# A change to a kernel

A Trainium2 kernel in raw Bass. Each change is traced through the code before it is run; then its result is given, and at the end why.

## The inputs

From the reference program:

~~~python
D_MODEL = 1024
BATCH = 1
SEQ = 512
DEPTH = 2
HEAD_DIM = 64
D_MIX = D_MODEL
DN_HEADS = 6
DN_WIDTH = DN_HEADS * HEAD_DIM
FX_HEADS = 6
FX_WIDTH = FX_HEADS * HEAD_DIM
POOL_GROUPS = 4
POOL_WIDTH = D_MIX - DN_WIDTH - FX_WIDTH
POOL_GROUP_DIM = POOL_WIDTH // POOL_GROUPS
POOL_WINDOWS = (2, 4, 8, 16)
CONV_WIDTH = 4
DN_CHUNK = 64
FX_BLOCK = 128
D_FF = 2816
N_EXPERTS = 8
TOP_K = 2
D_FF_EXPERT = 1536
N_DENSE = (DEPTH + 1) // 2
N_MOE = DEPTH // 2
EPS = 1e-6
N_IN = 4 * DN_WIDTH + 2 * DN_HEADS + 3 * FX_WIDTH + FX_HEADS + POOL_WIDTH
F32 = jnp.float32
DEPTH_2 = 1
CHUNK = 64
N_MEM = 256
A_HEADS = 8
A_HEAD_DIM = 64
A_WIDTH = A_HEADS * A_HEAD_DIM
DECAY_LORA = 64
AAA_LORA = 64
GATE_LORA = 128
LNX_EPS = 64e-5
B_BLOCKS = 8
B_WIDTH = 512
B_BLOCK_DIM = B_WIDTH // B_BLOCKS
B_CONV = 4
LRU_C = 8.0
X_HEADS = 4
X_HEAD_DIM = D_MODEL // X_HEADS
FFN_CONV = 3
NORM_EPS = 1e-6
RWKV_COLS = 3 * A_WIDTH + DECAY_LORA + AAA_LORA + GATE_LORA
_drawn_inputs = setup_inputs
def setup_inputs(seed=0):
    out = dict(first_inputs(seed))
    for name, value in second_inputs(seed + 1).items():
        if name != "x":
            out[name + "_2"] = value
    return out
def setup_inputs(seed=0):
    import zlib
    import numpy as np
    out = dict(_drawn_inputs(seed))
    spreads = {}
    factors = {'fx_qnorm': 3.849,
     'fx_knorm': 3.444,
     'b_in_2': 2.725,
     'k_k_2': 8.0,
     'k_a_2': 3.254,
     'lnx_g_2': 4.09,
     'lnx_b_2': 8.0,
     'conv_b_b_2': 3.892,
     'b_rg_a_2': 8.0,
     'b_rg_x_2': 8.0,
     'norm_x_g_2': 8.0,
     'norm_mem_g_2': 7.849,
     'ffn_conv_b_2': 33.618,
     'norm_ffn_g_2': 8.0}
    for name, (base, spread) in spreads.items():
        noise = np.random.default_rng([zlib.crc32(name.encode()), seed]).standard_normal(out[name].shape)
        drawn = base * np.exp(spread * noise) if base else spread * noise
        out[name] = __import__('jax').numpy.asarray(drawn.astype(out[name].dtype))
    for name, factor in factors.items():
        out[name] = (out[name] * factor).astype(out[name].dtype)
    return out
~~~

## The kernel

This version passes the check below. Parts that the changes do not touch are left out, as marked.

~~~python
import math
from contextlib import ExitStack
import concourse.bass as bass
from concourse import mybir
F32 = mybir.dt.float32
F32R = mybir.dt.float32r
ALU = mybir.AluOpType
ACT = mybir.ActivationFunctionType
AX = mybir.AxisListType
P = 128
T = 512
D = 1024
DT = D // P
TT = T // P
HD = 64
CH = 64
NCH = T // CH
# ... lines 18 to 20 left out
EARLY, EARLY_AT = DT // 2 * 3 * P, 223_200
# ... lines 22 to 31 left out
def turn_identity(m, pe, out, n):
    for _ in range(n):
        pe.transpose(out, m.ident[:, :], m.ident[:, :])
# ... lines 35 to 38 left out
    def sb(self, name, shape, dt=F32):
        self.tensors += 1
        return self.enter_context(self.nc.sbuf_tensor(f"{self.what}_{self.tensors}_{name}", shape, dt))
    def banks(self):
        return self.m.all_banks
    def sem(self, name):
        s = self.m.free_sems.pop() if self.m.free_sems else self.nc.alloc_semaphore(f"{name}_{self.what}_{len(self.sems)}")
        self.sems.append(s)
        return s
# ... lines 48 to 60 left out
        self.root, self.scaled, self.steps, self.opened = root, scaled, steps, opened
# ... lines 62 to 66 left out
        src = ap.rearrange("(k p) -> k p", p=width)
# ... lines 68 to 95 left out
    m.early = Early(m, EARLY_AT)
    m.ident = persist.sb("ident", [P, P])
    m.ones = persist.sb("ones", [P, P])
# ... lines 99 to 101 left out
    m.eps = persist.sb("eps", [P, 1])
# ... lines 103 to 106 left out
    m.act_lo = persist.sb("act_lo", [P, DT, T], F32R)
# ... lines 108 to 111 left out
        ps = ph.banks()
        zeroed, filled, const, masked = ph.sem("zeroed"), ph.sem("filled"), ph.sem("const"), ph.sem("masked")
        x_landed = [ph.sem(f"x_landed{t}") for t in range(TT)]
        turned, copied_even, copied_odd = ph.sem("turned"), ph.sem("copied_even"), ph.sem("copied_odd")
        block = ph.enter_context(nc.Block())
        places, at = [], 0
        for names, src, n, width, twice in params:
# ... lines 119 to 182 left out
    def __init__(self, m, ph, ps, x, gain, hi, lo, n=T, full=None, rstd=None, keep=None):
        self.m, self.x, self.gain, self.hi, self.lo, self.n = m, x, gain, hi, lo, n
# ... lines 185 to 192 left out
                ph.sem(s) for s in ("squared", "added", "added_high", "added_all", "summed", "root"))
# ... lines 194 to 255 left out
        self.tiles, self.hi, self.lo = tiles, hi, lo
        self.rounded, self.done = ph.sem("y_rounded"), ph.sem("y_done")
# ... lines 258 to 292 left out
        self.z, self.logs, self.hi, self.lo = z, logs, hi, lo
        self.rooted, self.scaled, self.rounded, self.done = (ph.sem(f"z_{n}") for n in ("rooted", "scaled", "rounded", "done"))
# ... lines 295 to 297 left out
        act.activation(self.logs, self.logs, ACT.Exp, scale=-0.5).then_inc(self.rooted, 1)
# ... lines 299 to 312 left out
def norm_of(m, gain, hi=None, lo=None, full=None, rstd=None, keep=None):
# ... lines 314 to 320 left out
class Early:
    def __init__(self, m, at):
        self.tile = m.nc.alloc_sbuf_tensor_at("early", [P, EARLY], F32, offset=at)
        self.landed, self.sent = m.nc.alloc_semaphore("early_landed"), 0
    def load(self, sp, sources):
        kt, width, at = sources[0].shape[1], sum(src.shape[2] for src in sources), 0
        for src in sources:
# ... lines 328 to 333 left out
    def __init__(self, groups, nf, load, hi, lo, dve, act=None, kt=DT, n=T, loads=(1, 1), after=None, tiles_a_group=1):
        self.groups, self.nf, self.load, self.hi, self.lo = groups, nf, load, hi, lo
        self.dve, self.act, self.kt, self.n, self.loads = dve, act, kt, n, loads
        self.after, self.tiles_a_group = after, tiles_a_group
        self.taken, self.base, self.begin, self.needs, self.by_rows = None, None, None, None, False
# ... lines 339 to 347 left out
        tiles = self.half(q)
# ... lines 349 to 374 left out
        w_hi = [ph.sb(f"w_hi{s}", [P, slot_size], F32R) for s in range(2)]
        w_lo = [ph.sb(f"w_lo{s}", [P, slot_size], F32R) for s in range(2)]
        ps = ph.banks()
        landed = [[ph.sem(f"landed{s}{q}") for q in range(2)] for s in range(2)]
        first = first and first(ph, ps[:, 7:8])
        rounded, split, full, taken = (ph.sem(s) for s in ("rounded", "split", "full", "taken"))
# ... lines 381 to 392 left out
        at = [[0, 0], [0, 0]]
# ... lines 394 to 418 left out
        parts = [range(0, half_kt), range(half_kt, jobs[0].kt)]
# ... lines 420 to 450 left out
        def walk(eng, split_group, empty, before, then, at_first, after_second, extra, opened=None):
# ... lines 452 to 686 left out
    def act(eng, g, b, n, src=None, func=ACT.Silu):
# ... lines 688 to 725 left out
    m.before = persist.sb("before", [P, CH])
# ... lines 727 to 736 left out
    for base, step, mult in ((0, 1, -HD), (HD - 1, -1, HD)):
# ... lines 738 to 745 left out
    def step(ins):
        nonlocal n
        n += 1
        ins.then_inc(done, 1)
        pool.wait_ge(done, n)
    def keep(view, base, pattern, mult, op=ALU.is_ge, fill=0.0):
        step(pool.affine_select(out=view, in_=view, compare_op=op, fill=fill, base=base, pattern=pattern,
                                channel_multiplier=mult))
# ... lines 754 to 784 left out
        ps = ph.banks()
# ... lines 786 to 978 left out
        ps = ph.banks()
# ... lines 980 to 1098 left out
def turn_part(m, ph, ps, pairs, n=T, banks=8):
    nt = n // P
    tiles = [(src, dst, tile) for src, dst, k in pairs for tile in range(k)]
    turned, kept = ph.sem("turned"), ph.sem("kept")
    def tensor(pe):
        for k, (src, _, tile) in enumerate(tiles):
# ... lines 1105 to 1117 left out
        turn = turn_part(m, ph, ph.banks(), pairs, n)
# ... lines 1119 to 1125 left out
def plain_job(m, w, first, groups, nf, dst, hi=None, lo=None, **more):
# ... lines 1127 to 1134 left out
    return Job(groups, nf, load, hi if hi is not None else m.act_hi, lo if lo is not None else m.act_lo, dve, n=more.get("n", T))
def add_job(m, w, ps, nf=2):
# ... lines 1137 to 1147 left out
HALF = DT // 2
COLS = 3 * P
# ... lines 1150 to 1154 left out
        w_hi = [ph.sb(f"w_hi{s}", [P, HALF, COLS], F32R) for s in range(2)]
        w_lo = [ph.sb(f"w_lo{s}", [P, HALF, COLS], F32R) for s in range(2)]
        ps = ph.banks()
        landed = [ph.sem(f"landed{s}") for s in range(3)]
        norm = first(ph, ps[:, 7:8])
        norm.weights_before = {1: 0, 4: 1}
        rounded, split, full, taken = (ph.sem(s) for s in ("rounded", "split", "full", "taken"))
        part_rounded, part_split = ph.sem("part_rounded"), ph.sem("part_split")
        parts = [slice(0, P), slice(P, COLS)]
# ... lines 1164 to 1168 left out
        bank = lambda g: 4 * (g % 2)
# ... lines 1170 to 1298 left out
def dn_aside(m, ph, ps, taken, l, mix, s, r, fx):
# ... lines 1300 to 1314 left out
    (tap, conv, silu, squared, summed, logged, rooted, normed) = (
        ph.sem(n) for n in ("tap", "conv", "silu", "squared", "summed", "logged", "rooted", "normed"))
    (fsquared, fsummed, flogged, frooted, fnormed) = (
        ph.sem(n) for n in ("fsquared", "fsummed", "flogged", "frooted", "fnormed"))
    g_act, g_dve, rows_done, spread, made, turned, kept = (
        ph.sem(n) for n in ("g_act", "g_dve", "rows_done", "spread", "made", "turned", "kept"))
# ... lines 1321 to 1323 left out
    consts, landed, pooled, p_full, p_kept = (ph.sem(n) for n in ("consts", "landed", "pooled", "p_full", "p_kept"))
# ... lines 1325 to 1377 left out
    def keep(act, n, dst, p, bank=7):
        act.wait_ge(turned, n)
        act.activation(dst[:, :, p * P:(p + 1) * P], ps[:, bank, :].rearrange("p (t n) -> p t n", t=TT), ACT.Copy).then_inc(kept, 1)
    def head_log(act, w, t):
        act.wait_ge(fsummed, 3 * w + t + 1)
        act.activation((fsq_q, fsq_k)[w][:, t, :], ps[:, 3, :], ACT.Ln, scale=(1.0, 1.0 / HD)[w],
                       bias=(eps_q, m.eps)[w][:, 0:1]).then_inc(flogged, 1)
# ... lines 1385 to 1390 left out
    def scalar(act, h):
# ... lines 1392 to 1425 left out
        if h == 8:
            for t in range(6):
                act.wait_ge(summed, t + 1)
                act.activation((sq_q, sq_k)[t // 3][:, t % 3, :], ps[:, 3 + 4 * (t % 2), :], ACT.Ln,
                               bias=m.eps[:, 0:1]).then_inc(logged, 1)
# ... lines 1431 to 1499 left out
    steps = [0]
    def step(dve, ins):
        steps[0] += 1
        ins.then_inc(pooled, 1)
        dve.wait_ge(pooled, steps[0])
    def means(dve, j):
        src, into, other = xp[:, j], spare[:, 0], spare[:, 1]
        for k in range(2 * j + 2):
# ... lines 1508 to 1511 left out
            src, into, other = into, other, into
# ... lines 1513 to 1594 left out
    def turn(pe, src, p, bank=7):
        for t in range(TT):
            last = pe.transpose(ps[:, bank, t * P:(t + 1) * P], src[:, p, t * P:(t + 1) * P], m.ident[:, :])
        last.then_inc(turned, 1)
# ... lines 1599 to 1665 left out
def forget_attention_part(m, ph, ps, r, fx, masked):
    H, PIECES = 6, 6 * TT
    q, k, v, v_tok, o_t, q_even, k_even = fx.q, fx.k, fx.v, fx.v_tok, fx.o, fx.q_even, fx.k_even
    prob, prob_t = (m.nc.alloc_sbuf_tensor_at(m.name(n), [P, DT, T], F32, offset=at) for n, at in (("prob", m.hi_at), ("prob_t", m.lo_at)))
    top, total = ph.sb("top", [P, 2, TT]), ph.sb("total", [P, 2, TT])
    v_turned, v_kept, even_copied, even_own, odd_own, odd_keys = (
        ph.sem(s) for s in ("v_turned", "v_kept", "even_copied", "even_own", "odd_own", "odd_keys"))
    scored, causal, topped, exped, inverse, normed, turned, kept, out_full, out_kept = (
        ph.sem(s) for s in ("scored", "causal", "topped", "exped", "inverse", "normed", "turned", "kept", "out_full", "out_kept"))
# ... lines 1675 to 1802 left out
    part.STEPS = PIECES + LAG + 3
    part.exped, part.kept, part.out_kept, part.PIECES, part.PAIRS = exped, kept, out_kept, PIECES, H // 2
    return part
def dn_core_phase(m, layer, r, fx, ready, then):
    nc = m.nc
    pairs, L = 3, 6
    with Phase(m, "core") as ph:
# ... lines 1810 to 1812 left out
        own = lambda p, k: (x, xt)[k][0:HD, p].rearrange("p k t n -> p (k t n)")
        ps = ph.banks()
# ... lines 1815 to 1817 left out
        low, exped = ph.sem("low"), ph.sem("exped")
# ... lines 1819 to 1823 left out
        weighed, squared, summed, logged, rounded, split = (
# ... lines 1825 to 2067 left out
        def _(dve):
# ... lines 2069 to 2133 left out
            for n, (t, tile) in enumerate(reversed(list(enumerate(ready)))):
                dve.wait_ge(rounded, n + 1)
                dve.tensor_tensor(m.act_lo[:, pairs + t, :], tile, m.act_hi[:, pairs + t, :].bitcast(F32), ALU.subtract).then_inc(split, 1)
# ... lines 2137 to 2147 left out
            dve.wait_ge(squared, pairs)
# ... lines 2149 to 2153 left out
    return [k_major(m.ins["w_in"][l])[:, rows, c:c + n] for c, n in ((2700, 32), (1536, 32), (1542, 32), (2674, 288))]
def first_tile(w, tile=0):
    return [k_major(w)[:, :, tile * P:(tile + 1) * P]]
def mixer(m, l, then, route=None):
# ... lines 2158 to 2165 stand in the diff
        fab = mix.sb("fab", [P, 4, T])
        spread_of = m.nc.alloc_sbuf_tensor_at(m.name("spread_of"), [P, 3, T], F32R, offset=fab_at + T * 4)
        r = Rule()
        r.heads, r.decayed = 6, True
# ... lines 2170 to 2182 left out
            r.last = s.sb("last", [P, 3, NCH])
# ... lines 2184 to 2213 left out
EXPERTS = 8
QUAD = P // 4
SLOTS = P + QUAD
ITEMS = (2 * T + EXPERTS * (SLOTS - 1)) // SLOTS
ITEM_COLS = 16
PICKED = 2 * P
ROUTE_AT = 181_248
class Route:
    EARLY = 6
    GAIN = "norm2_1"
# ... lines 2224 to 2245 stand in the diff
            eng.wait_ge(self.added, k - 1)
# ... lines 2247 to 2270 stand in the diff
        return Part(tensor=lambda pe, j, group, f: None, scalar=scalar, vector=vector, gpsimd=gpsimd)
def route_phase(m, route, x_tok, x_rows, place, lists, table, slots, spare, piece):
    nc = m.nc
    E, N = EXPERTS, ITEM_COLS
    assert ITEMS <= N
    with Phase(m, "route") as ph:
# ... lines 2277 to 2285 stand in the diff
        ints, more_ints = ph.sb("ints", [P, P], mybir.dt.int32), ph.sb("more_ints", [P, 4, QUAD], mybir.dt.int32)
        rows_i, first_i = ph.sb("rows_i", [P, N], mybir.dt.int32), ph.sb("first_i", [P, 1], mybir.dt.int32)
        own_i = ph.sb("own_i", [P, TT, N], mybir.dt.int32)
# ... lines 2289 to 2311 stand in the diff
        def _(pool):
            pool.iota(ints[:, :], [[1, P]], base=1, channel_multiplier=0).then_inc(consts, 1)
            pool.iota(more_ints[:, :, :], [[0, 4], [1, QUAD]], base=P + 1, channel_multiplier=0).then_inc(consts, 1)
            pool.iota(rows_i[:, :], [[1, N]], base=0, channel_multiplier=0).then_inc(consts, 1)
            pool.iota(first_i[:, :], [[0, 1]], base=0, channel_multiplier=1).then_inc(consts, 1)
            pool.iota(own_i[:, :, :], [[P, TT], [0, N]], base=0, channel_multiplier=1).then_inc(consts, 1)
            pool.memset(lower[:, :, :, :], 1.0).then_inc(filled, 1)
            pool.memset(tall[:, :], 0.0).then_inc(filled, 1)
            pool.memset(wide[:, :, :], 0.0).then_inc(filled, 1)
            pool.wait_ge(filled, 3)
            pool.memset(tall[ONE, :], 1.0).then_inc(filled, 1)
            pool.wait_ge(filled, 4)
            pool.affine_select(out=lower[:, :, :, :], in_=lower[:, :, :, :], compare_op=ALU.is_ge, fill=0.0, base=-1,
                               pattern=[[0, TT], [1, E], [-1, E]], channel_multiplier=0).then_inc(filled, 1)
        @block.sync
        def _(sp):
            for t in range(TT):
                sp.wait_ge(kept, 2 * t + 2)
                sp.dma_start(x_rows[t * P:(t + 1) * P, :], x_tok[:, t, :]).then_inc(stored, 16)
# ... lines 2331 to 2359 stand in the diff
                t, half = pieces[n]
                if n >= RING:
                    pe.wait_ge(kept, n - RING + 1)
# ... lines 2363 to 2399 stand in the diff
                                 wide[0:DEEP, :, :].rearrange("p a n -> p (a n)"), start=True, stop=True)
            last.then_inc(made, 1)
            pe.matmul(ps[0:1, 7, 0:N], expert[0:E, :], wide[0:E, 0, :], start=True, stop=True)
            pe.matmul(ps[0:1, 7, N:N + 1], m.ones[0:E, 0:1], tiles[0:E, :], start=True, stop=True).then_inc(made, 1)
        @block.vector
        def _(dve):
            n = 0
            def step(ins):
                nonlocal n
                n += 1
                ins.then_inc(v_done, 1)
# ... lines 2411 to 2424 stand in the diff
            step(dve.tensor_scalar(piece[:, 0:1], spare[:, 0:1], float(QUAD), None, ALU.is_ge))
            for q in (2, 3):
                step(dve.scalar_tensor_tensor(out=piece[:, 0:1], in0=spare[:, 0:1], scalar=float(q * QUAD), in1=piece[:, 0:1],
                                              op0=ALU.is_ge, op1=ALU.add))
            step(dve.tensor_scalar(piece[:, 1:2], piece[:, 0:1], 4.0, None, ALU.add))
            step(dve.tensor_copy(lists[:, :, :, 0], own_i[:, :, :]))
            step(dve.tensor_copy(slots[:, 0:P], ints[:, :]))
# ... lines 2432 to 2449 stand in the diff
            step(dve.tensor_reduce(chosen[:, :, :], above[:, :, :, :], AX.X, ALU.add))
            step(dve.tensor_scalar(chosen[:, :, :], chosen[:, :, :], 2.0, None, ALU.is_lt))
            dve.wait_ge(exped, 1)
# ... lines 2453 to 2472 stand in the diff
            step(dve.tensor_scalar(mine[0:E, :], item[0:E, :], end[0:E, :], None, ALU.is_lt))
            step(dve.tensor_scalar(before[0:E, :], item[0:E, :], begin[0:E, :], None, ALU.is_ge))
            for q, rows in enumerate((RUN, PROB, NTH)):
                step(dve.tensor_tensor(wide[rows, q, :], mine[0:E, :], before[0:E, :], ALU.mult))
            step(dve.tensor_scalar(shift[0:E, :], item[0:E, :], begin[0:E, :], -float(SLOTS), ALU.subtract, ALU.mult))
            step(dve.tensor_tensor(wide[ONE, 0, :], shift[0:E, :], wide[RUN, 0, :], ALU.mult))
            assert n == STEPS["wide"]
            result = lambda q: ps[:, 1, 0:TT * 3 * N].rearrange("p (t a n) -> p t a n", t=TT, a=3)[:, :, q, :]
            dve.wait_ge(made, 1)
# ... lines 2482 to 2485 left out
            dve.wait_ge(made, 2)
            step(dve.tensor_copy(table[0:1, 0:N + 1], ps[0:1, 7, 0:N + 1]))
def experts_phase(m, x_rows, y_rows, place, lists, table, slots, spare, piece, then):
# ... lines 2489 to 2492 left out
    RING = 9
    HALVES = 2 * U
    PLACE_OF = {}
    for q, group in enumerate([(0, 10), (2, 12), (3, 13), (5, 15), (6, 16), (8, 18), (9, 19), (1, 7, 14), (4, 11, 17)]):
# ... lines 2497 to 2502 left out
    SLOT_A, SLOT_B = DT * BANK, 6 * BANK
# ... lines 2504 to 2509 left out
    with Phase(m, "experts") as ph:
# ... lines 2511 to 2514 left out
        w_hi = [ph.sb(f"w_hi{s}", [P, SLOT_A], F32R) for s in range(2)]
        w_lo = [ph.sb(f"w_lo{s}", [P, SLOT_A], F32R) for s in range(2)]
# ... lines 2517 to 2527 left out
        ps = ph.banks()
        landed = [ph.sem(f"landed{s}") for s in range(RING)]
        (rounded, split, used, raw_used, picked, listed, list_kept, rows_asked, xg_turned, xg_rounded, xg_done, weighed, way_step, way_made,
         yo_kept, silu_done, silu_o_done, h_done, h_turned, ht_rounded, ht_done, ho_done, y_kept_first, y_kept_second, y_asked, y_free, all_sent, tile_turned, tile_added) = (
            ph.sem(s) for s in ("rounded", "split", "used", "raw_used", "picked", "listed", "list_kept", "rows_asked", "xg_turned", "xg_rounded",
                                "xg_done", "weighed", "way_step", "way_made", "yo_kept", "silu_done", "silu_o_done", "h_done", "h_turned", "ht_rounded", "ht_done", "ho_done",
                                "y_kept_first", "y_kept_second", "y_asked", "y_free", "all_sent", "tile_turned", "tile_added"))
# ... lines 2535 to 2547 left out
        def _(sp):
            def load(i, v, e):
                c = v % U
                for q in range(2):
                    ring = ring_of(2 * v + q)
# ... lines 2553 to 2620 left out
        def _(act):
            def round_half(i, v, q):
                n = halves(v)
                ring = ring_of(2 * v + q)
# ... lines 2625 to 2663 left out
        def _(dve):
# ... lines 2665 to 2695 left out
            with dve.Fori(0, items(dve)) as i:
                for v in range(U):
# ... lines 2698 to 2710 left out
                    if v == 3:
                        dve.scalar_tensor_tensor(out=way_back[:, 0:2], in0=of_slot[:, :, 2], scalar=0.0, in1=spare[:, :],
                                                 op0=ALU.is_equal, op1=ALU.mult).then_inc(way_step, 1)
# ... lines 2714 to 2730 left out
                    if v in (2, 4, 6):
                        j = v // 2 - 1
                        dve.wait_ge(ht_rounded, i * PAIRS + (j + 1))
                        dve.tensor_tensor(ht_lo[:, 4 * j:4 * j + 4, :], four(2 + j % 2), ht_hi[:, 4 * j:4 * j + 4, :].bitcast(F32),
                                          ALU.subtract).then_inc(ht_done, 1)
# ... lines 2736 to 2738 left out
                dve.tensor_scalar(y[:, BANK:D], ps[:, 7, :], slot_weight[:, 0:1], None, ALU.mult).then_inc(y_kept_second, 1)
# ... lines 2740 to 2750 left out
        def _(pe):
# ... lines 2752 to 2758 left out
            def turn_rows(n):
                pe.wait_ge(rows_landed, n * 32 + 32)
                for b in range(2):
                    for d in range(4 * b, 4 * b + 4):
                        last = pe.transpose(ps[:, b, (d % 4) * P:(d % 4 + 1) * P], xg[:, d * P:(d + 1) * P], m.ident[:, :])
                    last.then_inc(xg_turned, 1)
                for d in range(DT):
                    last = pe.transpose(ps[:, 3, d * QUAD:(d + 1) * QUAD], xg_o[:, d * P:(d + 1) * P], m.ident[0:QUAD, 0:QUAD])
                last.then_inc(xg_turned, 1)
            pe.nop().then_inc(used, 2)
# ... lines 2769 to 2775 stand in the diff
            with pe.Fori(0, items(pe)) as i:
                def turn(j):
                    pe.wait_ge(h_done, i * PAIRS + (j + 2))
                    pe.wait_ge(ht_done, i * PAIRS + (j + 1))
                    if j == 1:
                        pe.wait_ge(list_kept, i * 2 + 4)
                    for a in range(4):
                        pe.transpose(ps[:, 2 + j % 2, a * P:(a + 1) * P], h[:, a * P:(a + 1) * P], m.ident[:, :])
                    pe.transpose(ps[:, 5, 0:P], h_o[:, :], m.ident[:, :]).then_inc(h_turned, 1)
# ... lines 2785 to 2800 left out
                for v in range(U):
                    slot = v % 2
                    kt = DT if v < A else 6
                    first, begin, end = place_in(v)
# ... lines 2805 to 2817 left out
                    for k in range(kt):
                        if k % (kt // 2) == 0:
                            pe.wait_ge(split, i * (2 * U) + (2 * v + k // (kt // 2) + 5))
# ... lines 2821 to 2841 left out
            for c in range(2):
                for t in range(TT):
# ... lines 2844 to 2851 left out
                    for d in range(DT):
                        last = pe.transpose(ps[:, 2 * t + d // 4, (d % 4) * P:(d % 4 + 1) * P], rows_in[c][t][:, d * P:(d + 1) * P], m.ident[:, :])
                    last.then_inc(tile_turned, 1)
def moe_phase(m, route, then):
    x_rows = m.nc.dram_tensor("x_rows", [T, D], F32).ap()
    y_rows = m.nc.dram_tensor("y_rows", [3 * T, D], F32).ap()
    with Phase(m, "moe") as s:
        place, lists = s.sb("place", [P, TT, ITEM_COLS]), s.sb("lists", [P, TT, ITEM_COLS, 3])
# ... lines 2860 to 2866 stand in the diff
class SideTiles:
    def __init__(self, m, gain, rstd, weights, rows, at):
        place = lambda name, shape, offset: m.nc.alloc_sbuf_tensor_at(m.name(name), shape, F32, offset=offset)
        self.m, self.gain, self.rstd, self.weights, self.rows = m, gain, rstd, weights, rows
# ... lines 2871 to 2875 left out
        self.landed, self.stored = ([m.nc.alloc_semaphore(f"{n}{q}") for q in range(2)] for n in ("side_landed", "side_stored"))
        self.weighted, self.full, self.kept, self.scaled = (
            m.nc.alloc_semaphore(n) for n in ("side_weighted", "side_full", "side_kept", "side_scaled"))
    def load(self, sp, n):
        if n >= 2:
            sp.wait_ge(self.full, n - 1)
        sp.dma_start(self.w[n % 2][:, :, :], self.weights(n)).then_inc(self.landed[n % 2], 16)
    def store(self, sp, n):
        sp.wait_ge(self.scaled, n + 1)
        sp.dma_start(self.rows[:, n, :], self.stage[n % 2][:, :]).then_inc(self.stored[n % 2], 16)
    def weigh(self, pool):
        for k in range(DT):
            pool.tensor_scalar(self.h[k], self.m.xT[:, k, :], col(self.m, self.gain, k), None, ALU.mult).then_inc(self.weighted, 1)
    def tensor(self, pe, ps, n, steps=range(DT)):
        for k in steps:
            if n == 0:
                pe.wait_ge(self.weighted, k + 1)
            if k == 0:
                pe.wait_ge(self.landed[n % 2], 16 * (n // 2 + 1))
# ... lines 2895 to 2897 left out
            if k == DT - 1:
                last.then_inc(self.full, 1)
    def keep(self, act, ps, n):
        act.wait_ge(self.full, n + 1)
        if n >= 2:
            act.wait_ge(self.stored[n % 2], 16 * (n // 2))
        act.activation(self.stage[n % 2][:, :], ps[:, 6 + n % 2, :], ACT.Copy).then_inc(self.kept, 1)
# ... lines 2905 to 2907 left out
def rg_part(m, ph, ps, px, py, hi, lo, rg_w, gx, mult, lora_kept):
# ... lines 2909 to 2913 left out
    gelu, out, landed, conv, lam_a, lam_v, full, sig, v_done, a_done = (
        ph.sem(s) for s in ("gelu", "out", "landed", "conv", "lam_a", "lam_v", "full", "sig", "v_done", "a_done"))
    lam_cols = m.params[:, m.columns["lru_lambda"]:m.columns["lru_lambda"] + N]
    def sync(sp):
        for w, src in ((wa, "w_rg_a_2"), (wx, "w_rg_x_2")):
            sp.dma_start(w[:, :, :], i[src][0].rearrange("(j k) c d -> (k c) j d", k=2)).then_inc(landed, 16)
# ... lines 2920 to 2991 left out
        def step(ins):
            nonlocal n
            n += 1
            ins.then_inc(v_done, 1)
            dve.wait_ge(v_done, n)
# ... lines 2997 to 3011 left out
def shift_beside(m, ph, rw, job, at):
# ... lines 3013 to 3015 left out
    parts = [(13, 12, 11, 10), (9, 8, 7, 6), (5, 4, 3, 2), (1, 0)]
    hooks = [(1, 0), (1, 1), (2, 0), (2, 1)]
    def vector(dve, j, g):
# ... lines 3019 to 3021 left out
        tiles = parts[n]
# ... lines 3023 to 3094 left out
class LoraWeights:
    def __init__(self, m, at):
# ... lines 3097 to 3099 left out
        self.landed = m.nc.alloc_semaphore("lora_landed")
# ... lines 3101 to 3105 left out
def lora_part(m, ph, ps, rw, ld, a, g, lora):
    wa, wg = lora.wa, lora.wg
    full, kept, scaled = (ph.sem(s) for s in ("lora_full", "lora_kept", "lora_scaled"))
# ... lines 3109 to 3160 left out
    def step(self, dve, ins):
        self.n += 1
        ins.then_inc(self.done, 1)
        dve.wait_ge(self.done, self.n)
# ... lines 3165 to 3211 left out
def rw_scale_part(m, ph, rw, run, e, kk, b, bd, kd, last):
    N = 4
    r, k = rw[:, 0:4], rw[:, 4:8]
    v_done = ph.sem("v_done")
    chunks = lambda x: x.rearrange("p j (c t) -> p j c t", t=CH)
    def vector(dve):
        n = 0
        def step(ins):
            nonlocal n
            n += 1
            ins.then_inc(v_done, 1)
            dve.wait_ge(v_done, n)
# ... lines 3224 to 3230 left out
        for j in range(N):
            end = last[:, j, :].unsqueeze(2).to_broadcast([P, NCH, CH])
# ... lines 3233 to 3235 left out
def rw_scale_and_turn_phase(m, rw, run, e, kk, b, bd, kd, v, r, side):
    N = 4
    with Phase(m, "rw_scale") as ph:
        ps = ph.banks()
        scale = rw_scale_part(m, ph, rw, run, e, kk, b, bd, kd, r.last)
        turned, kept = ph.sem("turned"), ph.sem("kept")
        block = ph.enter_context(m.nc.Block())
        tiles = [(v, r.v_tok, j, 0) for j in range(N)] + [(kk, r.a_tok, j, 1) for j in range(N)]
# ... lines 3244 to 3540 left out
def cross_attention_phase(m, q, k, v_tok, o_t, then):
    nc = m.nc
    H, M = 4, 256
    with Phase(m, "cross") as ph:
        prob, prob_t = ph.sb("prob", [P, 2, TT, M]), ph.sb("prob_t", [P, 2, 2, T])
        top, total = ph.sb("top", [P, 2, TT]), ph.sb("total", [P, 2, TT])
        ps = ph.banks()
        scored, topped, exped, inverse, normed, turned, kept, out_full, out_kept = (
# ... lines 3549 to 3555 left out
        def _(pe):
# ... lines 3557 to 3563 left out
            def turn(h):
                pe.wait_ge(normed, TT * (h + 1))
                for j in range(2):
                    if h:
                        pe.wait_ge(kept, 2 * (h - 1) + j + 1)
                    for i in range(TT):
                        last = pe.transpose(ps[:, 4 + j, i * P:(i + 1) * P], prob[:, h % 2, i, j * P:(j + 1) * P], m.ident[:, :])
                    last.then_inc(turned, 1)
# ... lines 3572 to 3619 left out
        def _(act):
# ... lines 3621 to 3628 left out
            def keep(h):
                for j in range(2):
                    act.wait_ge(turned, 2 * h + j + 1)
                    if h >= 2:
                        act.wait_ge(out_full, 2 * (h - 1))
                    act.activation(prob_t[:, h % 2, j, :], ps[:, 4 + j, :], ACT.Copy).then_inc(kept, 1)
# ... lines 3635 to 3649 left out
def cross_mixer(m, q, k, mem_hi, mem_lo, o_at):
    i = m.ins
    M = 256
# ... lines 3653 to 3668 left out
def conv_ffn_phase(m, last):
# ... lines 3670 to 3672 left out
    def all_jobs(ph, ps, norm):
        buffers, conv, wide, result = swiglu_buffers(ph, half), ph.sb("conv", [P, T]), ph.sb("wide", [P, T]), []
# ... lines 3675 to 3753 left out
            def turn(n):
                half, t = pieces[n]
                for k in range(4):
                    if t == 0 and 4 * half + k in LATE:
                        pe.wait_ge(weighted, 4 * half + k - last.EARLY + 1)
                    one = pe.transpose(ps[:, n, k * P:(k + 1) * P], h[:, 4 * half + k, t * P:(t + 1) * P], m.ident[:, :])
                one.then_inc(turned, 1)
# ... lines 3761 to 3818 left out
~~~

## The check

Each version is built for the chip and then run in the instruction-level simulator with its race detector on. The run must end, and the outputs must be finite and agree with the reference within bounds. A version can fail by a data race, a semaphore race, a deadlock, NaN or inf, wrong values, a read of memory that it has not written, or a refusal by the build. The simulator fills memory that was never written with NaN and refuses most reads of bytes that still belong to an earlier tile.

## Change 1, to the kernel above

~~~diff
--- before.py
+++ after.py
@@ -2158,8 +2158,6 @@
     w = m.ins["w_in"][l]
     with Phase(m, "mix") as mix:
         dn = mix.sb("dn", [P, 12, T])
-        if route:
-            route.place_rest(-(-m.nc.sbuf_base // 32) * 32)
         fxp = mix.sb("fxp", [P, 9, T])
         xp = mix.sb("xp", [P, 2, T])
         fab_at = -(-m.nc.sbuf_base // 32) * 32
@@ -2224,22 +2222,12 @@
     def __init__(self, m):
         self.m = m
         self.h = m.nc.alloc_sbuf_tensor_at("route_h", [P, DT, T], F32, offset=ROUTE_AT)
-        self.hi = m.nc.alloc_sbuf_tensor_at("route_hi", [P, DT, T], F32R, offset=ROUTE_AT + DT * T * 4)
-        self.ring = m.nc.alloc_sbuf_tensor_at("route_sq", [P, 3, T], F32, offset=ROUTE_AT + 2 * DT * T * 4)
-        self.squared, self.added, self.weighted, self.rounded, self.split = (
-            m.nc.alloc_semaphore(f"route_{n}") for n in ("squared", "added", "weighted", "rounded", "split"))
-    def place_rest(self, at):
-        self.end = at + self.EARLY * T * 4
-        self.early_lo = self.m.nc.alloc_sbuf_tensor_at("route_lo", [P, self.EARLY, T], F32R, offset=at)
-    def lo(self, k):
-        return self.early_lo[:, k, :] if k < self.EARLY else self.m.act_lo[:, k, :]
+        self.ring = m.nc.alloc_sbuf_tensor_at("route_sq", [P, 3, T], F32, offset=ROUTE_AT + DT * T * 4)
+        self.squared, self.added, self.weighted = (m.nc.alloc_semaphore(f"route_{n}") for n in ("squared", "added", "weighted"))
     def square(self, act, k):
         if k > 2:
             act.wait_ge(self.added, k - 2)
         act.activation(self.ring[:, 1 + k % 2 if k else 0, :], self.m.xT[:, k, :], ACT.Square).then_inc(self.squared, 1)
-    def round(self, act, k):
-        act.wait_ge(self.weighted, k + 1)
-        act.activation(self.hi[:, k, :], self.h[:, k, :], ACT.Copy).then_inc(self.rounded, 1)
     def add(self, eng, k):
         eng.wait_ge(self.squared, k + 1)
         if k > 1:
@@ -2247,24 +2235,17 @@
         eng.tensor_tensor(self.ring[:, 0, :], self.ring[:, 0, :], self.ring[:, 1 + k % 2, :], ALU.add).then_inc(self.added, 1)
     def weigh(self, dve, k):
         dve.tensor_scalar(self.h[:, k, :], self.m.xT[:, k, :], col(self.m, self.GAIN, k), None, ALU.mult).then_inc(self.weighted, 1)
-    def rest(self, dve, k):
-        dve.wait_ge(self.rounded, k + 1)
-        dve.tensor_tensor(self.lo(k), self.h[:, k, :], self.hi[:, k, :].bitcast(F32), ALU.subtract).then_inc(self.split, 1)
     def aside(self, job):
         def scalar(act, j, group):
             if group >= 1:
                 act.wait_ge(job.taken, job.base + group)
                 for k in (2 * group - 2, 2 * group - 1):
                     self.square(act, k)
-                    self.round(act, k)
         def vector(dve, j, group):
             if group >= 1:
                 dve.wait_ge(job.taken, job.base + group)
                 for k in (2 * group - 2, 2 * group - 1):
                     self.weigh(dve, k)
-            if group >= 2:
-                for k in (2 * group - 4, 2 * group - 3):
-                    self.rest(dve, k)
         def gpsimd(pool):
             for k in range(1, self.EARLY):
                 self.add(pool, k)
@@ -2277,9 +2258,7 @@
         h, acc = route.h, route.ring[:, 0, :]
         w = m.early.view(DT, E)
         w_landed = m.early.sent
-        w_hi, w_lo = ph.sb("w_hi", [P, DT, E], F32R), ph.sb("w_lo", [P, DT, E], F32R)
-        root_tok = ph.sb("root_tok", [P, TT])
-        by_expert = ph.sb("by_expert", [E, T])
+        root_tok, length_tok, no_root = ph.sb("root_tok", [P, TT]), ph.sb("length_tok", [P, TT]), ph.sb("no_root", [P, 1])
         logits, prob, chosen = (ph.sb(n, [P, TT, E]) for n in ("logits", "prob", "chosen"))
         top = ph.sb("top", [P, TT])
         above, ties, lower = (ph.sb(n, [P, TT, E, E]) for n in ("above", "ties", "lower"))
@@ -2289,23 +2268,23 @@
         item, expert = ph.sb("item", [P, N]), ph.sb("expert", [P, 1])
         chosen_t, run = ph.sb("chosen_t", [P, T]), ph.sb("run", [P, T])
         tall, wide = ph.sb("tall", [P, T]), ph.sb("wide", [P, 3, N])
-        tiles, more, begin, end = (ph.sb(n, [P, 1]) for n in ("tiles", "more", "begin", "end"))
+        LIMITS = -(-T // SLOTS)
+        tiles, begin, end = (ph.sb(n, [P, 1]) for n in ("tiles", "begin", "end"))
+        limits, more = (ph.sb(n, [P, LIMITS]) for n in ("limits", "more"))
         mine, shift, before = (ph.sb(n, [P, N]) for n in ("mine", "shift", "before"))
         RUN, PROB, NTH, ONE = (slice(32 * q, 32 * q + E) for q in range(4))
         DEEP = 3 * 32 + E
         ps = ph.banks()
-        (consts, filled, parts, summed, root, full, by_expert_done, logits_full, centred, exped, turned, kept, stored) = (
-            ph.sem(n) for n in ("consts", "filled", "parts", "summed", "root", "full", "by_expert_done", "logits_full", "centred", "exped",
-                                "turned", "kept", "stored"))
-        v_done, t_full, prob_kept, nth_full, ended, made = (
-            ph.sem(n) for n in ("v_done", "t_full", "prob_kept", "nth_full", "ended", "made"))
+        consts, filled, summed, root, logits_full, centred, exped, turned, kept, stored = (
+            ph.sem(n) for n in ("consts", "filled", "summed", "root", "logits_full", "centred", "exped", "turned", "kept", "stored"))
+        v_done, t_full, chosen_kept, prob_kept, nth_full, nth_kept, ended, made = (
+            ph.sem(n) for n in ("v_done", "t_full", "chosen_kept", "prob_kept", "nth_full", "nth_kept", "ended", "made"))
         block = ph.enter_context(nc.Block())
         pieces = [(t, half) for t in range(TT) for half in range(2)]
         RING = 5
         LATE = range(route.EARLY, DT)
-        LIMITS = range(SLOTS, T, SLOTS)
         STEPS, n = {}, 0
-        for name, steps in (("prob", 11 + 2 + 2 * TT + 8), ("chosen_t", 1), ("tiles", 2 + 2 * len(LIMITS)), ("wide", 11)):
+        for name, steps in (("root", 12 + 2), ("prob", 2 + 4 + 4), ("tiles", 3), ("wide", 10)):
             n += steps
             STEPS[name] = n
         @block.gpsimd
@@ -2331,29 +2310,31 @@
             sp.wait_ge(stored, 16 * TT)
         @block.scalar
         def _(act):
-            act.wait_ge(m.early.landed, w_landed)
-            act.activation(w_hi[:, :, :], w, ACT.Copy).then_inc(parts, 1)
             for k in LATE:
-                route.round(act, k)
                 route.square(act, k)
+            act.activation(no_root[:, :], m.ones[:, 0:1], ACT.Sqrt)
             act.wait_ge(summed, 1)
-            act.activation(root_tok[:, :], ps[:, 0, 0:TT], ACT.Ln, scale=1.0 / D, bias=m.eps[:, 0:1]).then_inc(root, 1)
-            act.wait_ge(root, 1)
-            act.activation(root_tok[:, :], root_tok[:, :], ACT.Exp, scale=-0.5).then_inc(root, 1)
-            act.wait_ge(root, 2)
+            act.activation(length_tok[:, :], ps[:, 0, 0:TT], ACT.Sqrt, scale=1.0 / D, bias=m.eps[:, 0:1]).then_inc(root, 1)
+            act.wait_ge(v_done, STEPS["root"])
             def keep(some):
                 for n in some:
                     t, half = pieces[n]
                     act.wait_ge(turned, n + 1)
                     act.activation(x_tok[:, t, half * BANK:(half + 1) * BANK], ps[:, 2 + n % RING, :], ACT.Copy,
                                    scale=root_tok[:, t:t + 1]).then_inc(kept, 1)
-            keep(range(0, 3))
-            act.wait_ge(centred, 1)
+            keep(range(0, 1))
+            act.wait_ge(centred, 3)
             act.activation(prob[:, :, :], prob[:, :, :], ACT.Exp).then_inc(exped, 1)
-            keep(range(3, 8))
+            keep(range(1, 4))
             act.wait_ge(t_full, 2)
+            act.activation(chosen_t[0:E, :], ps[0:E, 7, :], ACT.Copy).then_inc(chosen_kept, 1)
+            act.wait_ge(t_full, 3)
             act.wait_ge(filled, 5)
             act.activation(tall[PROB, :], ps[0:E, 1, :], ACT.Copy).then_inc(prob_kept, 1)
+            keep(range(4, 6))
+            act.wait_ge(nth_full, 1)
+            act.activation(tall[NTH, :], ps[0:E, 7, :], ACT.Copy).then_inc(nth_kept, 1)
+            keep(range(6, 8))
         @block.tensor
         def _(pe):
             def turn(n):
@@ -2363,37 +2344,36 @@
                 for k in range(4):
                     last = pe.transpose(ps[:, 2 + n % RING, k * P:(k + 1) * P], h[:, 4 * half + k, t * P:(t + 1) * P], m.ident[:, :])
                 last.then_inc(turned, 1)
-            turn_identity(m, pe, ps[:, 2, 0:P], 10)
-            pe.wait_ge(parts, 2)
+            pe.wait_ge(m.early.landed, w_landed)
             for k in range(DT):
-                pe.wait_ge(route.split, k + 1)
-                pe.matmul(ps[0:E, 1, :], w_lo[:, k, :], route.hi[:, k, :], start=k == 0, stop=False)
-                pe.matmul(ps[0:E, 1, :], w_hi[:, k, :], route.lo(k), start=False, stop=False)
-                last = pe.matmul(ps[0:E, 1, :], w_hi[:, k, :], route.hi[:, k, :], start=False, stop=k == DT - 1)
-            last.then_inc(full, 1)
+                pe.wait_ge(route.weighted, k + 1)
+                for t in range(TT):
+                    last = pe.matmul(ps[:, 7, t * E:(t + 1) * E], h[:, k, t * P:(t + 1) * P], w[:, k, :], start=k == 0 and t == 0,
+                                     stop=k == DT - 1 and t == TT - 1, skip_group_check=True)
+            last.then_inc(logits_full, 1)
+            for n in range(2):
+                turn(n)
             pe.wait_ge(route.added, DT - 1)
             for t in range(TT):
                 last = pe.matmul(ps[:, 0, t:t + 1], acc[:, t * P:(t + 1) * P], m.ones[:, 0:1], start=True, stop=True)
             last.then_inc(summed, 1)
-            pe.wait_ge(by_expert_done, 1)
-            for t in range(TT):
-                last = pe.transpose(ps[:, 7, t * E:(t + 1) * E], by_expert[:, t * P:(t + 1) * P], m.ident[0:E, 0:E])
-            last.then_inc(logits_full, 1)
-            for n in range(8):
+            for n in range(2, 5):
                 turn(n)
-            turn_identity(m, pe, ps[:, 1, 0:P], 22)
+            pe.wait_ge(root, 1)
+            turn_identity(m, pe, ps[:, 1, 0:P], 6)
             pe.wait_ge(v_done, STEPS["prob"])
-            pe.wait_ge(root, 1)
-            for b, src in enumerate((chosen, prob)):
+            for b, src in ((0, chosen), (7, chosen), (1, prob)):
                 for t in range(TT):
                     last = pe.transpose(ps[0:E, b, t * P:(t + 1) * P], src[:, t, :], m.ident[:, :])
                 last.then_inc(t_full, 1)
-            pe.wait_ge(v_done, STEPS["chosen_t"])
+            pe.wait_ge(chosen_kept, 1)
             pe.matmul(ps[0:E, 7, :], m.upto[0:E, 0:E], chosen_t[0:E, :], start=True, stop=True).then_inc(nth_full, 1)
             pe.wait_ge(v_done, STEPS["tiles"])
             pe.matmul(ps[0:E, 0, 0:1], m.upto[0:E, 0:E], tiles[0:E, :], start=True, stop=True).then_inc(ended, 1)
+            for n in range(5, 8):
+                turn(n)
             pe.wait_ge(prob_kept, 1)
-            turn_identity(m, pe, ps[:, 1, 0:P], 24)
+            pe.wait_ge(nth_kept, 1)
             pe.wait_ge(v_done, STEPS["wide"])
             for t in range(TT):
                 last = pe.matmul(ps[:, 1, t * 3 * N:(t + 1) * 3 * N], tall[0:DEEP, t * P:(t + 1) * P],
@@ -2411,14 +2391,8 @@
                 dve.wait_ge(v_done, n)
             for k in LATE:
                 route.weigh(dve, k)
-            dve.wait_ge(parts, 1)
-            dve.tensor_tensor(w_lo[:, :, :], w, w_hi[:, :, :].bitcast(F32), ALU.subtract).then_inc(parts, 1)
-            for k in range(route.EARLY - 2, DT):
-                route.rest(dve, k)
             for k in LATE:
                 route.add(dve, k)
-            dve.wait_ge(full, 1)
-            dve.tensor_copy(by_expert[:, :], ps[0:E, 1, :]).then_inc(by_expert_done, 1)
             dve.wait_ge(consts, 5)
             step(dve.tensor_copy(spare[:, 0:1], first_i[:, :]))
             step(dve.tensor_scalar(spare[:, 1:2], spare[:, 0:1], float(P), None, ALU.add))
@@ -2432,18 +2406,22 @@
             step(dve.tensor_copy(slots[:, P:PICKED].rearrange("p (c n) -> p c n", c=4), more_ints[:, :, :]))
             step(dve.tensor_copy(item[:, :], rows_i[:, :]))
             step(dve.tensor_copy(expert[:, :], first_i[:, :]))
+            step(dve.tensor_scalar(limits[:, :], item[:, 0:LIMITS], float(SLOTS), None, ALU.mult))
             dve.wait_ge(logits_full, 1)
-            dve.wait_ge(root, 2)
-            step(dve.tensor_tensor(logits[:, :, :], ps[:, 7, 0:TT * E].rearrange("p (t e) -> p t e", t=TT),
-                                   root_tok[:, :].unsqueeze(2).to_broadcast([P, TT, E]), ALU.mult))
-            step(dve.tensor_reduce(top[:, :], logits[:, :, :], AX.X, ALU.max))
-            dve.tensor_tensor(prob[:, :, :], logits[:, :, :], top[:, :].unsqueeze(2).to_broadcast([P, TT, E]),
-                              ALU.subtract).then_inc(centred, 1)
-            for t in range(TT):
-                own = logits[:, t, :].unsqueeze(2).to_broadcast([P, E, E])
-                other = logits[:, t, :].unsqueeze(1).to_broadcast([P, E, E])
-                step(dve.tensor_tensor(above[:, t], other, own, ALU.is_gt))
-                step(dve.tensor_tensor(ties[:, t], other, own, ALU.is_equal))
+            step(dve.tensor_copy(logits[:, :, :], ps[:, 7, 0:TT * E].rearrange("p (t e) -> p t e", t=TT)))
+            dve.wait_ge(root, 1)
+            step(dve.reciprocal(root_tok[:, :], length_tok[:, :]))
+            assert n == STEPS["root"]
+            spread = lambda ap: ap.unsqueeze(2).to_broadcast([P, TT, E])
+            dve.tensor_reduce(top[:, :], logits[:, :, :], AX.X, ALU.max).then_inc(centred, 1)
+            dve.wait_ge(centred, 1)
+            dve.tensor_tensor(prob[:, :, :], logits[:, :, :], spread(top[:, :]), ALU.subtract).then_inc(centred, 1)
+            dve.wait_ge(centred, 2)
+            dve.tensor_tensor(prob[:, :, :], prob[:, :, :], spread(root_tok[:, :]), ALU.mult).then_inc(centred, 1)
+            own = logits[:, :, :].unsqueeze(3).to_broadcast([P, TT, E, E])
+            other = logits[:, :, :].unsqueeze(2).to_broadcast([P, TT, E, E])
+            step(dve.tensor_tensor(above[:, :, :, :], other, own, ALU.is_gt))
+            step(dve.tensor_tensor(ties[:, :, :, :], other, own, ALU.is_equal))
             dve.wait_ge(filled, 5)
             step(dve.tensor_tensor(ties[:, :, :, :], ties[:, :, :, :], lower[:, :, :, :], ALU.mult))
             step(dve.tensor_tensor(above[:, :, :, :], above[:, :, :, :], ties[:, :, :, :], ALU.add))
@@ -2453,20 +2431,15 @@
             step(dve.tensor_tensor(prob[:, :, :], prob[:, :, :], chosen[:, :, :], ALU.mult))
             step(dve.tensor_reduce(top[:, :], prob[:, :, :], AX.X, ALU.add))
             step(dve.reciprocal(top[:, :], top[:, :]))
-            step(dve.tensor_tensor(prob[:, :, :], prob[:, :, :], top[:, :].unsqueeze(2).to_broadcast([P, TT, E]), ALU.mult))
+            step(dve.tensor_tensor(prob[:, :, :], prob[:, :, :], spread(top[:, :]), ALU.mult))
             assert n == STEPS["prob"]
             dve.wait_ge(t_full, 1)
-            step(dve.tensor_copy(chosen_t[0:E, :], ps[0:E, 0, :]))
-            assert n == STEPS["chosen_t"]
-            step(dve.tensor_tensor_scan(run[0:E, :], m.ones[0:E, 0:1].to_broadcast([E, T]), chosen_t[0:E, :], 0.0, ALU.mult, ALU.add))
-            step(dve.tensor_scalar(tiles[0:E, :], run[0:E, T - 1:T], 0.0, None, ALU.is_gt))
-            for limit in LIMITS:
-                step(dve.tensor_scalar(more[0:E, :], run[0:E, T - 1:T], float(limit), None, ALU.is_gt))
-                step(dve.tensor_tensor(tiles[0:E, :], tiles[0:E, :], more[0:E, :], ALU.add))
+            step(dve.tensor_tensor_scan(run[0:E, :], m.ones[0:E, 0:1].to_broadcast([E, T]), ps[0:E, 0, :], 0.0, ALU.mult, ALU.add))
+            step(dve.tensor_scalar(more[0:E, :], limits[0:E, :], run[0:E, T - 1:T], None, ALU.is_lt))
+            step(dve.tensor_reduce(tiles[0:E, :], more[0:E, :], AX.X, ALU.add))
             assert n == STEPS["tiles"]
+            dve.wait_ge(chosen_kept, 1)
             step(dve.tensor_tensor(tall[RUN, :], run[0:E, :], chosen_t[0:E, :], ALU.mult))
-            dve.wait_ge(nth_full, 1)
-            step(dve.tensor_copy(tall[NTH, :], ps[0:E, 7, :]))
             dve.wait_ge(ended, 1)
             step(dve.tensor_copy(end[0:E, :], ps[0:E, 0, 0:1]))
             step(dve.tensor_tensor(begin[0:E, :], end[0:E, :], tiles[0:E, :], ALU.subtract))
@@ -2769,7 +2742,7 @@
             pe.nop().then_inc(raw_used, HALVES)
             pe.nop().then_inc(h_turned, 1)
             pe.nop().then_inc(silu_done, 1)
-            turn_identity(m, pe, ps[:, 7, 0:P], 22)
+            turn_identity(m, pe, ps[:, 7, 0:P], 10)
             list_slots(0)
             turn_identity(m, pe, ps[:, 7, 0:P], 52)
             turn_rows(0)
@@ -2860,7 +2833,6 @@
         table, slots = s.sb("table", [1, ITEM_COLS + 1], mybir.dt.int32), s.sb("slots", [P, PICKED])
         spare, piece = s.sb("spare", [P, 2]), s.sb("piece", [P, 2])
         with Phase(m, "moe2") as s2:
-            s2.sb("rest_of_route", [P, -(-(route.end - m.nc.sbuf_base) // 4)])
             x_tok = s2.sb("x_tok", [P, TT, D])
             route_phase(m, route, x_tok, x_rows, place, lists, table, slots, spare, piece)
         experts_phase(m, x_rows, y_rows, place, lists, table, slots, spare, piece, then)
~~~

### Trace

1. Hunks in order.
 - `mixer`: `place_rest` goes.
 - `Route`: `route_hi`, `route_lo`, `rounded` and `split` go; `route_sq` moves to `ROUTE_AT + DT*T*4`.
 - `aside`: `round` and `rest` go.
 - Route buffers: `w_hi`, `w_lo`, `by_expert` go; `length_tok`, `no_root`, `limits` and a wider `more` come.
 - Semaphores and `STEPS` are recast.
 - Scalar queue: Sqrt replaces Ln/Exp; it also copies `chosen_t` and `tall[NTH]`.
 - Tensor queue: fp32 logits go straight into bank 7; the turns are interleaved; `chosen` is transposed twice.
 - Vector queue: reciprocal, centring in three operations, batched comparisons, scan from PSUM, limits in one operation.
 - Experts: 22 warm-up turns become 10. `moe_phase`: the `rest_of_route` padding goes.

2. Placement. `route_h` covers 181,248 to 197,632. The ring takes 3*512*4 = 6144 bytes, to 203,776. The early tile starts at 223,200. The old `route_hi` covered 197,632 to 214,016, so the ring's new bytes lie inside space that the same `aside` already wrote. Its slot 2 is first written at group 1 (k = 1), where `hi[2]` came at group 2. Who else might hold those bytes is in left-out lines; `route_h` right below and `hi[0]`, `hi[1]` were written at group 1. `x_tok` only moves lower once the padding goes, and the phase drops 512 + 2048 bytes. No printed line still names `route.hi`, `route.end` or `lo`.

3. Do the removed waits leave `h` unguarded? The tensor queue runs `pe.wait_ge(route.weighted, k + 1)` for k = 0..7. `aside` weighs k = 0..5 at groups 1, 2, 3 and the vector queue weighs 6 and 7. The turns come after the wait for 8, so every read of `h` follows its write. The weights have `pe.wait_ge(m.early.landed, w_landed)` ahead of their only reader.

4. Logits in PSUM. Is a start flag on one column slice enough? At k=0, t=0 it clears the bits over bank 7 in all four quadrants (M = 128). The t=1..3 matmuls at k=0 find clear bits in columns 8..31 and overwrite; k=1..7 accumulate. This is the Trainium skill's PSUM idiom of `first_mm` only on the first matmul in a bank with disjoint columns. Shapes: stationary `h` [128,128], moving `w` [128,8], output [128,8], tokens on partitions, as the vector copy reads them.

5. Step counts. Setup: spare 2, piece 1+2+1, lists, slots, slots, item, expert, limits = 12; logits copy and reciprocal give 14, the constant "root". Then above, ties, two tie steps, reduce, is_lt = 6, and mult, reduce, reciprocal, mult = 4, total 24 = "prob". Scan, more, reduce give 27 = "tiles". `tall[RUN]`, end, begin, mine, before, three wides, shift, wide[ONE] = 10, giving 37 = "wide". All assertions hold.

6. Root path. The scalar queue takes Sqrt of bank 0 after `summed` and increments `root`; the vector queue waits for it, then runs the reciprocal under `step`. Scalar reads of `root_tok` come after `act.wait_ge(v_done, STEPS["root"])`, value 14, reachable only after that reciprocal. `no_root` is written and never read. Both `m.ones` and `m.eps` are persistent and already in use.

7. Softmax chain on the vector queue. In this chain each same-engine read-after-write needs a semaphore wait or an explicit drain. `top` is read after centred 1, `prob` is rewritten after centred 2, and scalar Exp waits for 3. The vector queue reads `prob` after `exped`, and `top` is rewritten only then. (raw - max) * root with positive root equals the old centred value; ranking by raw logits gives the same order.

8. Batched comparisons. `own` has free steps 8,1,0 with counts 4,8,8; `other` 8,0,1. That is three free dimensions, fitting the three-dimensional patterns the Trainium skill gives for tensor_tensor. The own/other axes match the old per-t form and the `lower` mask.

9. Limits. ceil(512/160) = 4, so `limits` = 0, 160, 320, 480. `limits < run_total` counts exactly what >0, >160, >320, >480 counted. The pointer scalar is [8,1] fp32. The scan takes `ones` from SBUF and only one tensor from PSUM, within the VectorE rule.

10. Banks 0, 7, 1. After v_done 24 (logits read from 7 done) and root 1 (bank 0 read done), `chosen` goes to 0, then 7, and `prob` to 1. The vector scan reads bank 0 at t_full 1 while the tensor queue writes 7 and 1. Scalar reads bank 7 at t_full 2, and the upto matmul rewrites 7 only after `chosen_kept`. Scalar reads bank 1 at t_full 3; the `made` matmuls into 1 wait for `prob_kept`. The `ended` matmul into bank 0 waits for 27, after the scan. The final bank 7 writes follow `nth_kept`. No collision appears.

11. Removed block: the vector queue's `nth_full` wait and `tall[NTH]` copy. Scalar now waits `nth_full`, having earlier waited filled 5 (memsets of `tall` done), and copies. The tensor queue waits `nth_kept` before reading `tall`. The vector queue writes `tall[RUN]` on partitions 0..7, scalar on 32..39 and 64..71: disjoint. `chosen_t` is read by both engines only after `chosen_kept`.

12. Can the turns deadlock? Turns 0..4 use banks 2..6 with no wait. Turns 5, 6, 7 need kept 1, 2, 3; scalar reaches 4 with `keep(range(1, 4))` before waiting for any t_full, and those need turned up to 4, all issued before `pe.wait_ge(root, 1)`. `keep(range(4, 6))` needs turned 6, from turn 5, whose predecessors are `chosen_kept` and v_done 27. Step 27 needs only t_full 1. `nth_kept` follows keep 5, and the tensor queue waits for it after turn 7. `keep(0)` needs turned 1, issued before `summed`. The vector queue needs `root` 1, which scalar increments before its own wait for 14. No cycle.

13. Sum chain: the pool adds 1..5 and the vector queue 6, 7, each with `added` waits; the tensor queue waits for 7 before reading `acc`. Squares wait for `added` k-2 before reusing a slot. Sync still waits kept 2t+2, and keeps run 0..7 in order.

14. Weighing. The riskiest new access is the second `chosen` transpose through bank 7, between logits, chosen and nth; `pe.wait_ge(v_done, STEPS["prob"])` and `pe.wait_ge(chosen_kept, 1)` close it. Remaining doubts are the hidden tenants above 197,632 and builder acceptance of the PSUM scan operand. The forecast is that it passes.

Verdict before the run: it passes the check (chance of passing: 86 in 100).

### Result

The version passed the check. It also gave the right result on a Trainium2 chip.

## Why change 1 passed

A near version failed with a data race:

~~~text
PsumBankConflict: PSUM bank conflict (core 0): Activation READ(psum) and the earlier DVE READ(psum) both use PSUM bank 0, partitions 0-31, and nothing orders them: the earlier instruction is DVE instruction #874 and engine Activation is only synchronized with DVE instructions through #873.
[cut]
~~~

From that version to this one:

~~~diff
--- before.py
+++ after.py
@@ -2327,7 +2327,7 @@
             act.activation(prob[:, :, :], prob[:, :, :], ACT.Exp).then_inc(exped, 1)
             keep(range(1, 4))
-            act.wait_ge(t_full, 1)
-            act.activation(chosen_t[0:E, :], ps[0:E, 0, :], ACT.Copy).then_inc(chosen_kept, 1)
             act.wait_ge(t_full, 2)
+            act.activation(chosen_t[0:E, :], ps[0:E, 7, :], ACT.Copy).then_inc(chosen_kept, 1)
+            act.wait_ge(t_full, 3)
             act.wait_ge(filled, 5)
             act.activation(tall[PROB, :], ps[0:E, 1, :], ACT.Copy).then_inc(prob_kept, 1)
@@ -2363,5 +2363,5 @@
             turn_identity(m, pe, ps[:, 1, 0:P], 6)
             pe.wait_ge(v_done, STEPS["prob"])
-            for b, src in enumerate((chosen, prob)):
+            for b, src in ((0, chosen), (7, chosen), (1, prob)):
                 for t in range(TT):
                     last = pe.transpose(ps[0:E, b, t * P:(t + 1) * P], src[:, t, :], m.ident[:, :])
~~~

The easiest place to break was the new reading of the transposed `chosen` by two engines. The vector queue scans `ps[0:E, 0, :]` after `t_full` 1, while the scalar queue copies the same values into `chosen_t`. Nothing orders the scan against that copy.

In the near version the scalar copy also read `ps[0:E, 0, :]` after `t_full` 1. The message names this kind of pair: Activation and DVE reads of bank 0, partitions 0-31, with Activation synchronized only through DVE #873. #874 is likely the scan, since step 25 follows the `STEPS["prob"]` value of 24.

Here `for b, src in ((0, chosen), (7, chosen), (1, prob))` makes a second copy, and scalar reads `ps[0:E, 7, :]` after `t_full` 2. The two reads may still overlap in time, but in different banks. `pe.wait_ge(chosen_kept, 1)` holds back the next bank 7 matmul, and `STEPS["tiles"]` holds back the next bank 0 one.

The deciding rule is in the message and in the Trainium skill's PSUM page: two engines may not touch one bank and quadrant together, two reads included. Before the change, only the vector queue read bank 0 here.

The trace in hindsight. Step 10 decided it: the vector scan reads bank 0, scalar reads bank 7 and then bank 1, and each rewrite waits for its reader. It did not say that two reads alone would collide, which is why the second transpose exists; step 14 named that transpose but quoted only the waits of the tensor queue around it. The recounts of 12, 14, 24, 27 and 37 agree with `STEPS`.

Step 2 left the tenants above 197,632 to left-out lines, and step 14 left open whether the builder accepts the PSUM scan operand. The pass settles both for this build, and the chip run gave the right result.

To carry over. When a change gives one PSUM result a second reader on another engine, check that the two reads are ordered or lie in different banks or quadrants, because waiting for the same producer does not order the readers.
